# A change to a kernel

A Trainium2 kernel in raw Bass. Each change is traced through the code before it is run; then its result is given, and at the end why.

## The inputs

From the reference program:

~~~python
D_MODEL = 1024
BATCH = 1
SEQ = 512
DEPTH = 1
CTX_LEN = 256
GRID_W = 64
ROPE_THETA = 10000.0
NORM_EPS = 1e-6
Q_BLOCK = 128
A_HEADS = 4
A_HEAD_DIM = 64
A_WIDTH = A_HEADS * 2 * A_HEAD_DIM
B_HEADS = 8
B_NOPE = 64
B_ROPE = 32
B_VDIM = 64
B_Q_RANK = 256
B_KV_RANK = 128
B_WIDTH = B_HEADS * B_VDIM
MIX_WIDTH = A_WIDTH + B_WIDTH
IN_WIDTH = 3 * A_WIDTH + B_Q_RANK + B_KV_RANK + B_ROPE
SPLIT_POINTS = (A_WIDTH, 2 * A_WIDTH, 3 * A_WIDTH, 3 * A_WIDTH + B_Q_RANK,
                3 * A_WIDTH + B_Q_RANK + B_KV_RANK)
FFN_HIDDEN = -(-8 * D_MODEL // (3 * 256)) * 256
DEPTH_2 = 2
HEAD_DIM = 64
A_HEADS_2 = 8
A_KV_HEADS = 2
NB_KH_MAX = 8
NB_KW = 16
C_HEADS = 16
C_KV_HEADS = 2
C_WINDOW = 128
D_FF = 2816
CONV_W = 3
LN_EPS = 1e-5
RMS_EPS = 1e-6
NEG = -1e30
DN_ALPHA = (2 * DEPTH_2) ** 0.25
DN_BETA = (8 * DEPTH_2) ** -0.25
N_EVEN = (DEPTH_2 + 1) // 2
N_ODD = DEPTH_2 // 2
A_Q = A_HEADS_2 * HEAD_DIM
A_KV = A_KV_HEADS * HEAD_DIM
B_W = B_HEADS * HEAD_DIM
def setup_inputs(seed=0):
    out = dict(first_inputs(seed))
    for name, value in second_inputs(seed + 1).items():
        if name != "x":
            out[name + "_2"] = value
    return out
def setup_inputs(seed=0):
    import zlib
    import numpy as np
    out = dict(_drawn_inputs(seed))
    spreads = {}
    factors = {'b_ada': 4.52,
     'q_a_norm': 8.0,
     'kv_a_norm': 8.0,
     'w_q_up': 2.722,
     'diff_lambda': 4.334,
     'diff_subln': 6.333,
     'ctx_2': 5.414,
     'ada_b_2': 5.933,
     'ev_q_gain_2': 8.0,
     'ev_k_gain_2': 8.0,
     'ev_rpb_2': 8.0,
     'od_sink_2': 8.0,
     'ffn_conv_b_2': 8.0}
    for name, (base, spread) in spreads.items():
        noise = np.random.default_rng([zlib.crc32(name.encode()), seed]).standard_normal(out[name].shape)
        drawn = base * np.exp(spread * noise) if base else spread * noise
        out[name] = __import__('jax').numpy.asarray(drawn.astype(out[name].dtype))
    for name, factor in factors.items():
        out[name] = (out[name] * factor).astype(out[name].dtype)
    return out
~~~

## The kernel

This version passes the check below. Parts that the changes do not touch are left out, as marked.

~~~python
import math
from contextlib import ExitStack
import numpy as np
import concourse.bass as bass
from concourse import mybir
F32 = mybir.dt.float32
F32R = mybir.dt.float32r
ALU = mybir.AluOpType
ACT = mybir.ActivationFunctionType
AX = mybir.AxisListType
P = 128
D = 1024
# ... lines 13 to 18 left out
LAT, CTX, ALL = (2, 3, 4, 5), (0, 1), (0, 1, 2, 3, 4, 5)
# ... lines 20 to 42 left out
    def up(self, key=0):
        self.n += self.unit
        self.at[key] = self.n
        return self.sem, self.unit
# ... lines 47 to 51 left out
    def wait_ge(self, sem, value):
        if value > self.had.get(sem.name, 0):
            self.had[sem.name] = value
            self.e.wait_ge(sem, value)
class Count:
    def wait_ge(self, *a, **k):
        return self
# ... lines 59 to 77 left out
class Kit:
    def __init__(self, nc, t, out, ctx):
# ... lines 80 to 87 left out
        for L in (1, 2):
# ... lines 89 to 103 left out
        for L in range(3):
# ... lines 105 to 131 left out
        def sig(name, unit=1):
            s = Sig(ctx.enter_context(nc.semaphore(name)), unit)
            self.sigs.append(s)
            return s
# ... lines 136 to 158 left out
        self.dv_ada = sig("dv_ada")
# ... lines 160 to 184 left out
        self.dv_xl = sig("dv_xl")
# ... lines 186 to 200 left out
        self.ac_whi = sig("ac_whi")
        self.ac_y = sig("ac_y")
        self.ac_gate = sig("ac_gate")
        self.ac_hi = sig("ac_hi")
        self.ac_wohi = sig("ac_wohi")
        self.ac_xh = sig("ac_xh")
        self.ac_end = sig("ac_end")
        self.pl_table = sig("pl_table")
# ... lines 209 to 214 stand in the diff
        self.bank = {}
    def cols(self, name, i=0, n=None):
        a, b = CC[name]
        return self.COLS[:, a + i:(a + i + n) if n else b]
    def rows(self, name):
        return self.ROWS[:, RR[name][0]:RR[name][1]]
    def con(self, name):
        return self.CON[:, KK[name][0]:KK[name][1]]
    def x(self, tt):
        return self.X[:, tt * 1024:(tt + 1) * 1024]
# ... lines 225 to 250 left out
    def out_parts(self, L, i):
        tt = WOUT_TT[L][i]
        return self.split_att[L]["REG"][:, i % 2 * 1024:i % 2 * 1024 + 1024], self.XL[:, tt * 1024:(tt + 1) * 1024]
# ... lines 254 to 259 left out
    def reg(self, L, a, b, c=None):
# ... lines 261 to 299 left out
        for _, tts in GROUPS[L]:
# ... lines 301 to 324 left out
    def result_bank(self, name, q):
        return self.ring_bank(2 * q + 2 if name == "A" else 2 * q) + 1
    def ada_landed(self, i, c):
        return (self.row_block_in if i in ADA_LOAD else self.ada_in)[c % 2]((i, c))
    def ends(self, key):
        return [x(key) for x in (self.pe_end, self.dv_end, self.ac_end, self.pl_end)]
def last_tile(L):
# ... lines 332 to 338 stand in the diff
    [("kva", 1024, 256, LAT + CTX), ("q2", 0, 512, LAT), ("q2", 512, 512, LAT)],
]
UNITS = []
for _ps in PROJ:
    _us = [(pi, kind, tt) for pi, (kind, _, _, tts) in enumerate(_ps) for tt in tts]
    UNITS.append([(u, *x) for u, x in enumerate(_us)])
W_IN = ["w_in", "ev_w_in", "od_w_in"]
W_OUT = ["w_out", "ev_w_out", "od_w_out"]
W_DOWN = ["w_ffn_out", "w_down1", "w_down2"]
WOUT_TT = [LAT, LAT + CTX, LAT]
# ... lines 349 to 362 left out
def turned_by_dve(L, u):
    return u % 2 == 1
def out_order(L):
    rest = range(2, len(WOUT_TT[L]))
    return [(0, 0), (1, 0), (0, 1), (1, 1)] + [(i, n) for i in rest for n in range(2)]
def out_split(L, p):
    i = p - 11 if L == 0 else p // 2 - 2 if p % 2 == 0 else -1
# ... lines 370 to 375 stand in the diff
    return max(u for u, *_ in UNITS[L] if has_turn(L, u))
def sync_program(k, e, w):
    t = k.t
    free = [[] for _ in range(6)]
    ada_free = [[], []]
    count = [0]
    def load(L, slot, key, src, a, b):
# ... lines 383 to 385 left out
    def ada(first, last):
        for i in range(first, last):
            layer, j, _ = ADA[i]
            wa = t["w_ada"] if layer == 0 else t[f"w_ada{layer}"]
            for c in range(8):
                s = count[0] % 2
                count[0] += 1
                for f in ada_free[s]:
                    w.wait_ge(*f)
                e.dma_start(k.ADAW[:, s * 1024:(s + 1) * 1024],
                            wa[c * P:(c + 1) * P, j * 1024:(j + 1) * 1024]).then_inc(*k.ada_in[s].up((i, c)))
                ada_free[s] = [k.dv_ada((i, c, vecs(i)[-1]))]
                yield
            yield
            yield
    def step(bg, n=1):
        for _ in range(n):
            next(bg, None)
    def project(L):
        for pi, (kind, c0, n, tts) in enumerate(PROJ[L]):
# ... lines 406 to 410 left out
    def w_out(L):
        for n in range(2):
            for h in range(2):
                load(L, h, ("wo", L, n), wk(t[W_OUT[L]], 4 * h, 4, 512 * n, 512), 4, 512)
                free[h] = [k.dv_wolo((L, n, h, 1))]
    def ffn(L, bg):
        def fetch(pi):
            q = PLAN[L][pi]
            if q[0] == "up":
                load(L, pi % 2, ("ff", L, pi), t[f"w_up{L}"][q[2]], 8, 256)
            else:
                load(L, pi % 2, ("ff", L, pi), wk(t[W_DOWN[L]], q[3], q[4], 512 * q[2], 512), q[4], 512)
            free[pi % 2] = [k.dv_wlo((L, pi, 1))]
        fetch(0)
# ... lines 425 to 431 stand in the diff
            if hp == 1:
                w.wait_ge(*k.pe_score((1, 23)))
            elif hp > 1:
                w.wait_ge(*k.dv_max((1, 2 * (24 + 6 * (hp - 2) + 5) + h % 2)))
            o = bias_place(h)
            e.dma_start(k.reg(1, o, o + 896), t["nb"][h]).then_inc(*k.nb_in[h % 4].up(h))
    bg = ada(0, 1)
    step(bg)
    for u in range(4):
        load(0, u, ("shift", u), wk(t["w_ada"], 2 * u, 2, 0, 1024), 2, 1024)
        free[u] = [k.pe_shift(u)]
        step(bg)
    step(bg, 100)
    project(0)
    for g in range(2):
        load(0, 2 + 2 * g, ("qup", g), wk(t["w_q_up"], 0, 2, 384 * g, 384), 2, 384)
        free[2 + 2 * g] = [k.pe_proj(("qup", g, 5))]
        load(0, 3 + 2 * g, ("kvup", g), wk(t["w_kv_up"], 0, 1, 512 * g, 512), 1, 512)
        free[3 + 2 * g] = [k.pe_proj(("kvup", g, 5))]
    w_out(0)
    for s in range(2):
        ada_free[s] = [k.dv_ada((3, 6 + s, 0))]
# ... lines 454 to 468 stand in the diff
    freed = [[] for _ in range(8)]
    def take(key):
        b = rot["set"][rot["n"] % len(rot["set"])]
        rot["n"] += 1
        k.bank[key] = b
        for s in freed[b]:
            w.wait_ge(*s)
        return b
    def ada(first, last):
        for i in range(first, last):
            layer, j, _ = ADA[i]
            for _ in range(9):
                yield
            for v in vecs(i):
                a = k.ACC[:, v * 1024:(v + 1) * 1024]
                w.wait_ge(*k.con_in())
                if j in (2, 5):
                    for h in range(2):
                        b = take(("ada", i, v, h))
                        w.wait_ge(*k.dv_ada((i, 7, v)))
                        m = e.matmul(PS[:, b, :], ones, a[:, h * 512:(h + 1) * 512], start=True, stop=True)
                        m.then_inc(*k.pe_ada.up((i, v, h) if h == 0 else (i, v)))
                        freed[b] = [k.dv_g((i, v, h))]
                else:
                    b = take(("ada", i, v))
                    w.wait_ge(*k.dv_ada((i, 7, v)))
                    for c in range(8):
                        m = e.matmul(PS[:, b, c:c + 1], a[:, c * P:(c + 1) * P], ones[:, 0:1], start=True, stop=True)
                    m.then_inc(*k.pe_ada.up((i, v)))
                    freed[b] = [k.dv_mod((layer, v, j))]
            yield
    def step(bg, n=1):
        for _ in range(n):
            next(bg, None)
# ... lines 503 to 544 left out
    def project(L):
        have, late = set(), []
        hh, hl = k.ht(L)
        for pi, (kind, c0, n, tts) in enumerate(PROJ[L]):
            parts = [[x.rearrange("p (a b) -> p a b", a=4) for x in k.weights(L, h, n)] for h in range(2)]
            pairs = unit_pairs(L, pi)
            for pair in pairs:
# ... lines 552 to 557 left out
                for h in range(2):
                    wh, wl = parts[h]
                    for b, (u, _, _, tt) in zip(bs, pair):
                        s = slice(tt * P, (tt + 1) * P)
# ... lines 562 to 710 left out
    def pairs(a, items, bg):
# ... lines 712 to 714 left out
        for n, (p, j) in enumerate(flat):
# ... lines 716 to 718 left out
            if j == 1:
                if n >= 5:
                    a.out_pair(p - 2, 5, items[p - 2]["v"])
                step(bg, ada_steps(p))
# ... lines 723 to 729 left out
    def w_out(L, bg):
        for x in (k.dv_end, k.ac_end, k.pl_end):
            w.wait_ge(*x(("att", L)))
        for i, n in out_order(L):
            tt = WOUT_TT[L][i]
            xh, xl = k.out_parts(L, i)
            b = take(("wo", L, tt, n))
            for c in range(8):
                wh, wl = k.out_weights(L, n, c // 4)
                x = slice(c * P, (c + 1) * P)
                w.wait_ge(*k.ac_xh((L, tt, c // 4)))
# ... lines 741 to 753 stand in the diff
        for gi, (vec, tts) in enumerate(groups):
            for c in range(8):
                b = take(("fx", L, gi, c))
                for i, tt in enumerate(tts):
                    w.wait_ge(*k.mid_ready(L, tt))
                    m = e.transpose(PS[:, b, i * P:(i + 1) * P], k.x(tt)[:, c * P:(c + 1) * P], ident)
                m.then_inc(*k.pe_xt.up(("f", L, gi, c)))
                freed[b] = [k.dv_y(("fx", L, gi, c)) if c % 2 else k.ac_y(("fx", L, gi, c))]
        def up(pi, gi, wh, wl):
            T = len(groups[gi][1]) * P
            def three(b, j, c, first, last):
                h_, l_ = wh[:, c, j * P:(j + 1) * P], wl[:, c, j * P:(j + 1) * P]
                e.matmul(PS[:, b, 0:T], h_, HH[gi][:, c, :], start=first, stop=False)
                e.matmul(PS[:, b, 0:T], h_, HL[gi][:, c, :], start=False, stop=False)
                return e.matmul(PS[:, b, 0:T], l_, HH[gi][:, c, :], start=False, stop=last)
            if pi == 0:
                bs = [take(("up", L, pi, gi, j)) for j in range(2)]
                for c in range(8):
                    w.wait_ge(*k.dv_lo(("fx", L, gi, c)))
                    w.wait_ge(*k.dv_wlo((L, pi, c // 4)))
                    for j in range(2):
                        m = three(bs[j], j, c, c == 0, c == 7)
                        if c == 7:
                            m.then_inc(*k.pe_up.up((L, pi, gi, j)))
            else:
                bs = []
                for j in range(2):
                    bs.append(take(("up", L, pi, gi, j)))
                    for c in range(8):
                        w.wait_ge(*k.dv_wlo((L, pi, c // 4)))
                        m = three(bs[j], j, c, c == 0, c == 7)
                    m.then_inc(*k.pe_up.up((L, pi, gi, j)))
            if L == 0:
                freed[bs[0]], freed[bs[1]] = [k.ac_y((L, pi, gi))], [k.dv_y((L, pi, gi))]
            else:
                freed[bs[0]], freed[bs[1]] = [k.dv_y((L, pi, gi, 0))], [k.dv_y((L, pi, gi, 1))]
        def down(pi, gi, tt, b, c, n, us):
# ... lines 791 to 793 left out
            s = slice((tt - groups[gi][1][0]) * P, (tt - groups[gi][1][0] + 1) * P)
# ... lines 795 to 798 left out
                e.matmul(PS[:, b, :], ah, wh[:, i, :], start=first, stop=False)
                e.matmul(PS[:, b, :], ah, wl[:, i, :], start=False, stop=False)
                m = e.matmul(PS[:, b, :], al, wh[:, i, :], start=False, stop=last)
            return m
        ups = [pi for pi, q in enumerate(plan) if q[0] == "up"]
        for pi, q in enumerate(plan):
            us = chunks[q[1]]
            if q[0] == "up":
# ... lines 807 to 813 stand in the diff
            if g < len(chunks) - 1:
                if c == 0:
                    bs = {tt: take(("down", L, g, h, tt)) for _, tts in groups for tt in tts}
                for gi, (vec, tts) in enumerate(groups):
                    for tt in tts:
                        m = down(pi, gi, tt, bs[tt], c, n, us)
                        if c + n == len(us):
                            m.then_inc(*k.pe_down.up((L, g, h, tt)))
                            freed[bs[tt]] = [k.dv_yg((L, g, h, tt))]
                        elif (gi, tt) == (len(groups) - 1, tts[-1]):
                            m.then_inc(*k.pe_down.up((L, pi)))
            elif h == 1:
                for gi, (vec, tts) in enumerate(groups):
                    for tt in tts:
                        for hh in range(2):
                            b = take(("down", L, g, hh, tt))
# ... lines 830 to 836 stand in the diff
    b = take("shift")
    w.wait_ge(*k.ac_cs())
    for u in range(4):
        w.wait_ge(*k.ring_in[u](("shift", u)))
        v = k.ring(0, u, 2, 1024)
        for i in range(2):
            kk = 2 * u + i
# ... lines 844 to 847 left out
        step(bg)
    freed[b] = [k.dv_mod((0, 1, 0))]
    step(bg, 100)
# ... lines 851 to 854 left out
    bg = ada(1, 4)
    a = PairAtt("A", 0, 6, 2)
    QT, KT, V = k.reg(0, 0, 2048, 4), k.reg(0, 2048, 5120, 4), k.reg(0, 5120, 8192, 6)
    for i in range(16):
        h, tt = i // 4, LAT[i % 4]
# ... lines 860 to 865 left out
        step(bg, i % 2)
# ... lines 867 to 872 left out
    CQT, CKVT, _ = k.latents()
# ... lines 874 to 925 left out
        QB, KB, VB = b_views(k, g)
        for hp in range(2):
            for tt in LAT:
                hs = (2 * hp, 2 * hp + 1)
                items.append({"mm": [full_mm(QB[:, h, (tt - 2) * P:(tt - 1) * P], KB[:, h, :]) for h in hs], "nkt": 6,
                              "v": [lambda i, h=h, VB=VB: VB[:, i, h * 64:(h + 1) * 64] for h in hs]})
    pairs(a, items, bg)
# ... lines 933 to 938 stand in the diff
    for L in (1, 2):
        project(L)
        rot["set"], rot["n"] = [6, 7], 0
        scores_ready(L)
        a = PairAtt(L, L, 4, 4)
        items = layer1_items(k) if L == 1 else layer2_items(k)
# ... lines 945 to 953 stand in the diff
        return 512 * u if u < 2 else (u - 1) % 4 * 1536
    if L == 1:
        if u < 6:
            return 768 * u if u < 2 else 2048 + 768 * (u - 2)
        return (u - 6) % 2 * 3072 if u < 12 else u % 6 * 1024
    return 2048 + 384 * u if u < 6 else (u - 6) % 4 * 1536
def scratch_free(k, L, u):
# ... lines 961 to 990 left out
def turned_to(k, L, u):
    _, pi, kind, tt = UNITS[L][u]
    at, lat = slice(tt * P, (tt + 1) * P), slice((tt - 2) * P, (tt - 1) * P)
# ... lines 994 to 1037 left out
        for tt in LAT:
# ... lines 1039 to 1071 left out
    tts = [tt for _, ts in GROUPS[L] for tt in ts]
# ... lines 1073 to 1087 left out
    pi = ups[i - back]
# ... lines 1089 to 1091 left out
def vector_program(k, e, w):
    PS, X = k.PS, k.X
    def ada(first, last):
        for i in range(first, last):
            layer, j, _ = ADA[i]
            for c in range(8):
                raw = k.ADAW[:, c % 2 * 1024:(c % 2 + 1) * 1024]
                for v in vecs(i):
# ... lines 1100 to 1102 left out
                    if c == 0:
                        if ada_before(i, v) is not None:
                            w.wait_ge(*k.pe_ada((ada_before(i, v), v)))
                        e.tensor_scalar(a, raw, k.CS[:, col:col + 1], None, ALU.mult).then_inc(*k.dv_ada.up((i, c, v)))
                    else:
                        w.wait_ge(*k.dv_ada((i, c - 1, v)))
                        e.scalar_tensor_tensor(out=a, in0=raw, scalar=k.CS[:, col:col + 1], in1=a, op0=ALU.mult,
                                               op1=ALU.add).then_inc(*k.dv_ada.up((i, c, v)))
# ... lines 1111 to 1113 left out
            for v in vecs(i):
                if j in (2, 5):
                    w.wait_ge(*k.gate_in[2 * v + (j == 5)](layer))
                    for h in range(2):
                        g = k.gate(v, j)[:, h * 512:(h + 1) * 512]
                        w.wait_ge(*k.pe_ada((i, v, 0) if h == 0 else (i, v)))
                        e.tensor_tensor(g, g, k.ps(("ada", i, v, h)), ALU.add).then_inc(*k.dv_g.up((i, v, h)))
                else:
                    w.wait_ge(*k.pe_ada((i, v)))
                    e.scalar_tensor_tensor(out=k.mod(layer, v, {0: 0, 1: 1, 3: 2, 4: 3}[j]), in0=k.ps(("ada", i, v))[:, 0:8],
# ... lines 1124 to 1126 left out
    def step(bg, n=1):
        for _ in range(n):
            next(bg, None)
# ... lines 1130 to 1134 left out
    def turn_x(L, vec, tts):
# ... lines 1136 to 1138 left out
        def low(c):
            w.wait_ge(*k.ac_hth((L, vec, c)))
            e.tensor_tensor(hl[:, c, off:off + n], k.turn_place(L, c, n), hh[:, c, off:off + n].bitcast(F32),
                            ALU.subtract).then_inc(*k.dv_htl.up((L, vec, c)))
        for c in range(8):
# ... lines 1144 to 1153 left out
            if c >= 2:
                low(c - 2)
        low(6)
        low(7)
    def split(L, pi, h):
# ... lines 1159 to 1163 left out
        for i, x in enumerate((slice(0, 2 * n), slice(2 * n, 4 * n))):
            w.wait_ge(*k.ac_phi((L, pi, h, i)))
            e.tensor_tensor(lo[:, x], raw[:, x], hi[:, x].bitcast(F32), ALU.subtract).then_inc(*k.dv_plo.up((L, pi, h, i)))
# ... lines 1167 to 1273 left out
        for pi in range(len(PROJ[L])):
# ... lines 1275 to 1324 left out
    def out_weights_low(L, n, h, i):
        hi, lo = k.out_weights(L, n, h)
        x = slice(2 * i, 2 * i + 2)
        w.wait_ge(*k.ac_wohi((L, n, h, i)))
        e.tensor_tensor(lo[:, x, :], k.ring(L, h, 4, 512)[:, x, :], hi[:, x, :].bitcast(F32),
                        ALU.subtract).then_inc(*k.dv_wolo.up((L, n, h, i)))
    def pairs(name, L, bg):
        items = items_of(k, L)
        n = 0
        for p, it in enumerate(items):
            for j in range(2):
                if n >= 3:
                    pt_tail(name, L, n - 3, items[(n - 3) // 2]["nkt"], 5, 3)
                w.wait_ge(*k.pe_score((name, n)))
                largest(name, n, it["nk"])
                if n:
# ... lines 1341 to 1348 stand in the diff
    def packed_pairs(L):
        items = items_of(k, L)
        for p, it in enumerate(items + [None]):
            for n in (2 * p, 2 * p + 1) if it is not None else ():
                S, j = k.scores(L, n), n % 2
                w.wait_ge(*k.pe_score((L, p)))
                low = k.small("att", n)
                if it["bias"]:
# ... lines 1357 to 1362 left out
                    lowest(S[:, 256:768], k.reg(1, o, o + 512), first, low).then_inc(*k.dv_max.up((L, n)))
                elif "sink" in it:
                    nk, sink = it["nkt"] * P, k.sinks()[:, it["sink"][j]:it["sink"][j] + 1]
                    w.wait_ge(*k.pl_table("window"))
                    e.tensor_copy(S[:, nk:nk + 1], sink).then_inc(*k.dv_bias.up((L, n)))
                    w.wait_ge(*k.dv_bias((L, n)))
                    lowest(S[:, 0:nk], it["table"], sink, low).then_inc(*k.dv_max.up((L, n)))
                else:
                    largest(L, n, it["nk"])
            for n in (2 * p, 2 * p + 1):
                if p:
# ... lines 1374 to 1381 stand in the diff
        a, r, nb = (k.small("ln", tt, i) for i in (14, 15, 16))
        for s in ready:
            w.wait_ge(*s)
        e.bn_stats(st[:, 0:6], x[:, 0:512])
        e.bn_stats(st[:, 6:12], x[:, 512:1024]).then_inc(*k.dv_sum.up((key, 0)))
        w.wait_ge(*k.dv_sum((key, 0)))
        e.bn_aggr(ag, st).then_inc(*k.dv_sum.up((key, 1)))
        w.wait_ge(*k.dv_sum((key, 1)))
        variance(key, ag[:, 1:2], a, 1.0, 1e-5)
        root_inverse(key, a, r)
        w.wait_ge(*k.dv_rstd(key))
        e.tensor_scalar(nb, ag[:, 0:1], r, -1.0, ALU.mult, ALU.mult).then_inc(*k.dv_nb.up(key))
        lg = k.ln_gain(stage, L)
        w.wait_ge(*k.ac_ln(key))
        w.wait_ge(*k.lg_in[0]((stage, L)))
        m = e.tensor_tensor(x, x, lg[:, 0:1024], ALU.mult)
        m.then_inc(*k.dv_sub.up(key))
        if tt == last_tile(L):
            w.wait_ge(*k.dv_sub(key))
            w.wait_ge(*k.lg_in[1]((stage, L)))
            e.tensor_tensor(x, x, lg[:, 1024:2048], ALU.add).then_inc(*k.dv_ln.up(key))
    def rms(key, tt, ready, gain=None):
# ... lines 1404 to 1414 left out
    def w_out(L, bg):
        late = None
        def after(tt):
            if L == 0:
                rms(("mid", tt), tt, [k.spilled[tt](0)])
            else:
                layer_norm("a", L, tt, [k.dv_x(("wo", L, tt, 1))])
        def low(i):
            xh, xl = k.out_parts(L, i)
            tt = WOUT_TT[L][i]
            for h in range(2):
                x = slice(h * 512, h * 512 + 512)
                w.wait_ge(*k.ac_xh((L, tt, h)))
# ... lines 1428 to 1438 stand in the diff
                y = k.att[L]["REG"][:, 13568 + 512 * slot:14080 + 512 * slot]
                w.wait_ge(*k.pe_wout((L, tt)))
                for s in k.g_made(L, 2, int(tt < 2)):
                    w.wait_ge(*s)
                if L == 0 and i >= 2:
                    w.wait_ge(*k.pl_x(("wo", 0, WOUT_TT[0][i - 2], n)))
                e.tensor_tensor(y, k.ps(("wo", L, tt, n)), k.G[:, gi * 1024 + n * 512:gi * 1024 + (n + 1) * 512],
                                ALU.mult).then_inc(*k.dv_yg.up(("wo", L, tt, n)))
                if L:
                    w.wait_ge(*k.dv_yg(("wo", L, tt, n)))
                    w.wait_ge(*k.old_in[tt](("wo", L)))
# ... lines 1450 to 1463 stand in the diff
        ups, order = ups_of(L), residuals(L)
        n_ys = 4
        at = {x: i for i, x in enumerate(order)}
        def split_up(pi):
            q = plan[pi]
            a, b = (8, 256) if q[0] == "up" else (q[4], 512)
            raw = k.STG[:, pi % 2 * 2048:pi % 2 * 2048 + a * b]
            hi, lo = (F[n][:, pi % 2 * 2048:pi % 2 * 2048 + a * b] for n in ("WH", "WL"))
            half = (a // 2) * b
            for i, x in enumerate((slice(0, half), slice(half, a * b))):
                w.wait_ge(*k.ac_whi((L, pi, i)))
                e.tensor_tensor(lo[:, x], raw[:, x], hi[:, x].bitcast(F32), ALU.subtract).then_inc(*k.dv_wlo.up((L, pi, i)))
# ... lines 1476 to 1499 left out
        def after(tt):
# ... lines 1501 to 1504 left out
            else:
                layer_norm("f", L, tt, ready)
# ... lines 1507 to 1509 left out
        for gi, (vec, tts) in enumerate(groups):
# ... lines 1511 to 1515 left out
            def low(c):
                y = F["TMP"][:, c % 4 * 512:c % 4 * 512 + T]
                w.wait_ge(*k.ac_hi(("fx", L, gi, c)))
                e.tensor_tensor(HL[gi][:, c, :], y, HH[gi][:, c, :].bitcast(F32), ALU.subtract).then_inc(*k.dv_lo.up(("fx", L, gi, c)))
            for c in range(8):
# ... lines 1521 to 1531 left out
                if c >= 2:
                    low(c - 2)
            low(6)
            low(7)
        late = None
        for pi, q in enumerate(plan):
# ... lines 1538 to 1542 left out
            if q[0] == "up":
                i = ups.index(pi)
                for gi, (vec, tts) in enumerate(groups):
                    T = len(tts) * P
                    ps = [k.ps(("up", L, pi, gi, j)) for j in range(2)]
# ... lines 1548 to 1566 left out
                    e.tensor_tensor(AL[:, lc, :], z, AH[:, lc, :].bitcast(F32), ALU.subtract).then_inc(*k.dv_lo.up((L, pi, gi)))
            else:
# ... lines 1569 to 1572 left out
                            for tt in tts:
                                residual(g, h, tt)
                elif h == 1:
                    for _, tts in groups:
                        for tt in tts:
                            residual(g, 0, tt)
                            if late is not None:
                                after(late)
# ... lines 1581 to 1587 stand in the diff
    bg = ada(0, 1)
    step(bg, 5)
    w.wait_ge(*k.pe_shift(3))
    w.wait_ge(*k.col_in())
    for v in range(2):
        e.tensor_tensor(k.mod(0, v, 0), k.ps("shift")[:, v:16:2], k.cols("ba", 0, 8), ALU.add).then_inc(*k.dv_mod.up((0, v, 0)))
    step(bg, 100)
    LT, lt, lam4 = k.reg(0, 0, 128), k.small("lam", 0, 0, 2), k.rows("lam").rearrange("p (a c b) -> p a c b", a=2, c=2)
# ... lines 1596 to 1600 left out
    e.tensor_tensor(k.NLT[:, 0:1], lt[:, 1:2], lt[:, 0:1], ALU.subtract).then_inc(*k.dv_lam.up("diff"))
# ... lines 1602 to 1613 left out
    bg = ada(1, 4)
    for i in range(18):
# ... lines 1616 to 1624 left out
        if i < 16:
            step(bg, i % 2)
    e.drain().then_inc(*k.dv_end.up("A"))
    ss, sa, sr = (k.small("sub", 0, 16 * i, 16) for i in range(3))
    for i, tt in enumerate(LAT):
# ... lines 1630 to 1636 left out
    for i, tt in enumerate(LAT):
# ... lines 1638 to 1647 left out
            e.tensor_scalar(QB[:, :, i * P:(i + 1) * P], src, S_B, None, ALU.mult).then_inc(*k.dv_turned.up(("up", n)))
        else:
            e.tensor_copy(KB[:, :, (i - 4) * P:(i - 3) * P], src).then_inc(*k.dv_turned.up(("up", n)))
# ... lines 1651 to 1658 left out
                turned_up(n - 1)
            w.wait_ge(*(k.pe_turn(("up", n - 3)) if n >= 3 else k.dv_sum(("cat", 3))))
            w.wait_ge(*k.pe_proj(("qup" if i < 4 else "kvup", g, tt)))
            if i < 4:
                rope(("up", n), ps[:, :, 64:96], 4, "cosb", "sinb", 32, tt, X[:, o + 384:o + 512], X[:, o + 512:o + 640])
            else:
                e.tensor_copy(ov[:, :, 0:64], ps[:, :, 0:64]).then_inc(*k.dv_bank.up(("up", n)))
        turned_up(n)
# ... lines 1667 to 1672 stand in the diff
    for L in (1, 2):
        for s in k.ends(("ff", L - 1)):
            w.wait_ge(*s)
        project(L)
        w.wait_ge(*k.pe_proj((L, UNITS[L][-1][0])))
# ... lines 1678 to 1686 stand in the diff
    def copy(dst, src, scale=None):
        if scale is None:
            return e.activation(dst, src, ACT.Copy)
        return e.activation(dst, src, ACT.Copy, scale=scale)
    def root(key, a):
        w.wait_ge(*k.dv_var(key))
        e.activation(a, a, ACT.Sqrt).then_inc(*k.ac_root.up(key))
    def rms(key, tt, square, ready):
        for s in ready:
            w.wait_ge(*s)
        e.activation(square, k.x(tt), ACT.Square, accum_out=k.small("rms", tt, 0)).then_inc(*k.ac_sq.up(key))
        root(key, k.small("rms", tt, 1))
    def layer_norm(stage, L, tt):
        key, x = (stage, L, tt), k.x(tt)
        root(key, k.small("ln", tt, 14))
        w.wait_ge(*k.dv_nb(key))
        e.activation(x, x, ACT.Identity, bias=k.small("ln", tt, 16), scale=k.small("ln", tt, 15)).then_inc(*k.ac_ln.up(key))
# ... lines 1704 to 1725 left out
    def split(L, pi, h):
# ... lines 1727 to 1732 left out
        for i, x in enumerate((slice(0, 2 * n), slice(2 * n, 4 * n))):
# ... lines 1734 to 1791 left out
        for pi in range(len(PROJ[L])):
# ... lines 1793 to 1811 left out
    def power(name, L, n, nk, at, sign=1.0):
# ... lines 1813 to 1815 left out
    def out_weights_high(L, n, h, i):
        hi, _ = k.out_weights(L, n, h)
        x = slice(2 * i, 2 * i + 2)
# ... lines 1819 to 1822 left out
    def pairs(name, L):
# ... lines 1824 to 1838 left out
        if L:
            for p, it in enumerate(items):
# ... lines 1841 to 1849 left out
                if out_split(L, p):
                    out_weights_high(L, 0, *out_split(L, p))
# ... lines 1852 to 1856 left out
        for p, it in enumerate(items):
# ... lines 1858 to 1865 left out
            if out_split(0, p):
                out_weights_high(0, 0, *out_split(0, p))
# ... lines 1868 to 1872 left out
    def w_out(L):
        def norm(tt):
            if L == 0:
                o = 8192 + 1024 * (tt % 2)
                rms(("mid", tt), tt, k.reg(0, o, o + 1024), [k.pl_x(("wo", 0, tt, n)) for n in range(2)])
            else:
                layer_norm("a", L, tt)
        def high(i):
            xh, _ = k.out_parts(L, i)
            tt = WOUT_TT[L][i]
            if i >= 2:
                w.wait_ge(*k.pe_wout((L, WOUT_TT[L][i - 2])))
            for h in range(2):
                x = slice(h * 512, h * 512 + 512)
                copy(xh[:, x], k.x(tt)[:, x]).then_inc(*k.ac_xh.up((L, tt, h)))
        for s in k.ends(("att", L)):
            w.wait_ge(*s)
        high(0)
        high(1)
        for h in range(2):
            for i in range(2):
                out_weights_high(L, 1, h, i)
        for i, tt in enumerate(WOUT_TT[L]):
            if i + 2 < len(WOUT_TT[L]):
                high(i + 2)
            if i:
                norm(WOUT_TT[L][i - 1])
        norm(WOUT_TT[L][-1])
    def ffn(L):
        F, plan, chunks, groups = k.ff[L], PLAN[L], CHUNKS[L], GROUPS[L]
        HH, _ = k.halves(L)
        ups = ups_of(L)
        def split_up(pi):
# ... lines 1906 to 1910 left out
            w.wait_ge(*(k.pe_wout((L, WOUT_TT[L][-1])) if pi < 2 else k.split_done(L, pi - 2)))
            w.wait_ge(*k.ring_in[pi % 2](("ff", L, pi)))
            for i, x in enumerate((slice(0, half), slice(half, a * b))):
                copy(hi[:, x], raw[:, x]).then_inc(*k.ac_whi.up((L, pi, i)))
        split_up(0)
        for gi, (vec, tts) in enumerate(groups):
# ... lines 1917 to 1938 left out
        for pi, q in enumerate(plan):
# ... lines 1940 to 1952 left out
                        ps = k.ps(("up", L, pi, gi, j))[:, 0:T]
# ... lines 1954 to 1971 left out
            elif q[1] == len(chunks) - 1 and q[2] == 1:
                for _, tts in groups:
                    for tt in tts:
                        if L == 0:
                            rms(("fin", tt), tt, F["LG"][:, 1024:2048], [x_added(k, L, q[1], h, tt) for h in range(2)])
                        else:
                            layer_norm("f", L, tt)
# ... lines 1979 to 1981 left out
    for tt in ALL:
# ... lines 1983 to 1986 left out
    for tt in ALL:
# ... lines 1988 to 2021 left out
    for i, tt in enumerate(LAT):
# ... lines 2023 to 2036 left out
    for tt in LAT:
# ... lines 2038 to 2058 left out
    w_out(0)
    e.drain().then_inc(*k.ac_end.up(("wo", 0)))
    ffn(0)
    e.drain().then_inc(*k.ac_end.up(("ff", 0)))
    for L in (1, 2):
# ... lines 2064 to 2068 left out
        for tt in ALL if L == 1 else LAT:
# ... lines 2070 to 2072 left out
        w_out(L)
        e.drain().then_inc(*k.ac_end.up(("wo", L)))
        ffn(L)
        e.drain().then_inc(*k.ac_end.up(("ff", L)))
def gpsimd_program(k, e, w):
# ... lines 2078 to 2083 left out
    def row_blocks(first, last):
        cells = [(i, c) for i in range(first, last) for c in range(8)]
        for x, (i, c) in enumerate(cells):
            if x >= 2:
                pi, pc = cells[x - 2]
                w.wait_ge(*k.dv_ada((pi, pc, vecs(pi)[-1])))
            layer, j, _ = ADA[i]
            wa = t["w_ada"] if layer == 0 else t[f"w_ada{layer}"]
            e.dma_start(k.ADAW[:, c % 2 * 1024:(c % 2 + 1) * 1024],
                        wa[c * P:(c + 1) * P, j * 1024:(j + 1) * 1024]).then_inc(*k.row_block_in[c % 2].up((i, c)))
            yield
    def step(bg, n=1):
        for _ in range(n):
            next(bg, None)
# ... lines 2098 to 2117 left out
        for pi in range(len(PROJ[L])):
# ... lines 2119 to 2140 left out
    def layer_norm(stage, L, tt):
        if tt == last_tile(L):
            return
        x = k.x(tt)
        w.wait_ge(*k.dv_sub((stage, L, tt)))
        w.wait_ge(*k.lg_in[1]((stage, L)))
        e.tensor_tensor(x, x, k.ln_gain(stage, L)[:, 1024:2048], ALU.add).then_inc(*k.pl_x.up((stage, L, tt)))
    def w_out(L, blocks):
        for s in k.ends(("att", L)):
            w.wait_ge(*s)
        if L:
            gains("a", L)
        old = [k.reg(L, 2048 + i * 1024, 3072 + i * 1024) for i in range(len(WOUT_TT[L]))]
        for i, tt in enumerate(WOUT_TT[L]):
            if L:
                w.wait_ge(*k.spilled[tt](L) if tt in LAT or L == 1 else k.spilled[tt](1))
# ... lines 2157 to 2165 stand in the diff
                w.wait_ge(*k.pl_x(("wo", 0, tt, n)))
            e.dma_start(t["spill"][tt], k.x(tt)).then_inc(*k.spilled[tt].up(0))
        for i, tt in enumerate(LAT):
            y = [k.reg(0, 13568 + 512 * ((2 * i + n) % 4), 14080 + 512 * ((2 * i + n) % 4)) for n in range(2)]
            w.wait_ge(*k.old_in[tt](("wo", 0)))
            for n in range(2):
                w.wait_ge(*k.dv_yg(("wo", 0, tt, n)))
                e.tensor_tensor(k.x(tt)[:, n * 512:(n + 1) * 512], old[i][:, n * 512:(n + 1) * 512], y[n],
                                ALU.add).then_inc(*k.pl_x.up(("wo", 0, tt, n)))
            if i:
# ... lines 2176 to 2182 stand in the diff
        for s in k.ends(("wo", L)):
            w.wait_ge(*s)
        if L != 1:
            gains("f", L)
        if L < 2:
            for v in range(2 if L == 0 else 1):
                gate_bias(L + 1, 2, v, [])
        if L == 0:
# ... lines 2191 to 2206 left out
        def after(tt):
            if L:
                layer_norm("f", L, tt)
            if L == 2:
                w.wait_ge(*k.ln_ready("f", 2, tt))
                e.dma_start(k.out[(tt - 2) * P:(tt - 1) * P, :], k.x(tt)).then_inc(*k.out_st[tt - 2].up())
        late = None
        for pi, q in enumerate(plan):
            if q[0] == "up":
                for gi, (vec, tts) in enumerate(groups if L else ()):
                    T, i = len(tts) * P, ups.index(pi)
                    y = [F["TMP"][:, tmp_place(L, i, gi, j) * 512:tmp_place(L, i, gi, j) * 512 + T] for j in range(2)]
# ... lines 2219 to 2224 stand in the diff
            else:
                _, g, h, c0, n = q
                if g < len(chunks) - 1:
                    if c0 + n == chunks[g][-1] + 1:
                        for _, tts in groups:
                            for tt in tts:
                                residual(g, h, tt)
                elif h == 1:
# ... lines 2233 to 2243 left out
    for c in (6, 7):
        w.wait_ge(*k.dv_ada((0, c, 1)))
    blocks = row_blocks(1, 4)
    step(blocks, 10)
# ... lines 2248 to 2253 left out
        if i < 4:
            w.wait_ge(*k.dv_rope(("up", n)))
            e.tensor_tensor(ov[:, :, 64:96], heads(X[:, o + 384:o + 512], 4), heads(X[:, o + 512:o + 640], 4),
                            ALU.add).then_inc(*k.pl_rope.up(("up", n)))
        else:
            w.wait_ge(*(k.pe_turn(("up", n - 3)) if n >= 3 else k.dv_sum(("cat", 3))))
            e.tensor_copy(ov[:, :, 64:96], bc_mid(KR[:, i - 4, :], 4)).then_inc(*k.pl_kr.up(("up", n)))
    step(blocks, 8)
# ... lines 2262 to 2268 stand in the diff
            w.wait_ge(*s)
        for tt in ALL if L == 1 else LAT:
            w.wait_ge(*k.x_ready(L, tt))
            e.dma_start(t["spill"][tt], k.x(tt)).then_inc(*k.spilled[tt].up(L))
        if L == 2:
            windows()
        project(L)
        w.wait_ge(*k.pe_proj((L, UNITS[L][-1][0])))
        if L == 1:
# ... lines 2278 to 2289 stand in the diff
def build(nc, t, out):
    ctx = ExitStack()
    with ctx:
        k = Kit(nc, t, out, ctx)
        for program in (tensor_program, sync_program, scalar_program, vector_program, gpsimd_program):
            program(k, Count(), Waits(Count()))
        for s in k.sigs:
            s.n, s.counting = 0, False
# ... lines 2298 to 2353 left out
def kernel(**inputs):
# ... lines 2355 to 2371 left out
    feed = {
# ... lines 2373 to 2375 left out
        "w_kv_up": a["w_kv_up"][0], "w_out": a["w_out"][0], "w_up0": up_blocks(a["w_ffn_in"][0]),
# ... lines 2377 to 2393 left out
~~~

## The check

Each version is built for the chip and then run in the instruction-level simulator with its race detector on. The run must end, and the outputs must be finite and agree with the reference within bounds. A version can fail by a data race, a semaphore race, a deadlock, NaN or inf, wrong values, a read of memory that it has not written, or a refusal by the build. The simulator fills memory that was never written with NaN and refuses most reads of bytes that still belong to an earlier tile.

## Change 1, to the kernel above

~~~diff
--- before.py
+++ after.py
@@ -209,6 +209,7 @@
         self.pl_rope = sig("pl_rope")
         self.pl_kr = sig("pl_kr")
         self.pl_x = sig("pl_x")
+        self.pl_xl = sig("pl_xl")
         self.pl_gate = sig("pl_gate")
         self.pl_end = sig("pl_end")
         self.ident, self.ones = self.con("ident"), self.con("ones")
@@ -332,7 +333,7 @@
     return 1 if L == 1 else 5
 ADA = ([(0, 1, True), (0, 2, False), (0, 3, False), (0, 4, False), (0, 5, False)] + [(1, j, True) for j in range(6)]
        + [(2, 0, True), (2, 1, True)] + [(2, j, False) for j in range(2, 6)])
-ADA_LOAD = (1, 2, 3, 10, 16)
+ADA_LOAD = (1, 2, 3, 10)
 PROJ = [
     [("k", 512, 512, ALL), ("b", 1792, 160, CTX), ("b", 1536, 416, LAT), ("q", 0, 512, LAT), ("v", 1024, 512, ALL)],
     [("kva", 512, 256, ALL), ("qa", 0, 512, ALL), ("kb", 1280, 512, ALL), ("qb", 768, 512, ALL), ("vb", 1792, 512, ALL)],
@@ -370,6 +371,8 @@
     return (i // 2, i % 2) if 0 <= i < 4 else None
 def ada_steps(p):
     return 2 if p == 0 else 1 if p <= 10 else 0
+def ffn_steps(L, pi):
+    return (2, 3, 0)[pi] if L == 1 and pi < 3 else 2
 def has_turn(L, u):
     return UNITS[L][u][2] not in ("v", "vb")
 def last_turn(L):
@@ -425,7 +428,7 @@
         for pi in range(len(PLAN[L])):
             if pi + 1 < len(PLAN[L]):
                 fetch(pi + 1)
-            step(bg, 2)
+            step(bg, 0 if L == 1 and pi < 2 else 2)
         step(bg, 100)
     def neighbourhood(hp):
         for h in (2 * hp, 2 * hp + 1):
@@ -454,15 +457,15 @@
     ffn(0, ada(4, 10))
     for L in (1, 2):
         project(L)
-        for s in range(2):
-            ada_free[s] = [k.dv_ada((10, 6 + s, 1))]
         if L == 1:
+            for s in range(2):
+                ada_free[s] = [k.dv_ada((10, 6 + s, 1))]
             neighbourhood(0)
         w_out(L)
         if L == 1:
             for hp in range(1, 4):
                 neighbourhood(hp)
-        ffn(L, ada(11, 16) if L == 1 else iter(()))
+        ffn(L, ada(11, 16) if L == 1 else ada(16, 17))
 def tensor_program(k, e, w):
     PS, ident, ones = k.PS, k.ident, k.ones
     rot = {"set": list(range(8)), "n": 0}
@@ -741,13 +744,12 @@
                 w.wait_ge(*k.dv_wolo((L, n, c // 4, c % 4 // 2)))
                 e.matmul(PS[:, b, :], xh[:, x], wh[:, c % 4, :], start=c == 0, stop=False)
                 e.matmul(PS[:, b, :], xh[:, x], wl[:, c % 4, :], start=False, stop=False)
-                w.wait_ge(*k.dv_xl((L, tt, c // 4)))
+                w.wait_ge(*(k.pl_xl if L == 1 else k.dv_xl)((L, tt, c // 4)))
                 m = e.matmul(PS[:, b, :], xl[:, x], wh[:, c % 4, :], start=False, stop=c == 7)
             m.then_inc(*k.pe_wout.up((L, tt) if n else (L, tt, 0)))
             freed[b] = [k.dv_yg(("wo", L, tt, n))]
             if n:
-                step(bg, 3)
-        step(bg, 100)
+                step(bg, 3 if L == 0 else int(i < 5))
     def ffn(L, bg):
         F, plan, chunks, groups = k.ff[L], PLAN[L], CHUNKS[L], GROUPS[L]
         HH, HL = k.halves(L)
@@ -807,7 +809,7 @@
                 wh, wl = k.split(L, pi)
                 for gi in range(len(groups)):
                     up(pi, gi, wh, wl)
-                step(bg, 2)
+                step(bg, ffn_steps(L, pi))
                 continue
             _, g, h, c0, n = q
             c = c0 - us[0]
@@ -830,7 +832,7 @@
                             m = down(pi - 1 + hh, gi, tt, b, 0, n, us)
                             m.then_inc(*k.pe_down.up((L, g, hh, tt)))
                             freed[b] = [k.dv_yg((L, g, hh, tt))]
-            step(bg, 2)
+            step(bg, ffn_steps(L, pi))
         step(bg, 100)
     bg = ada(0, 1)
     step(bg)
@@ -933,6 +935,7 @@
     rot["set"], rot["n"] = list(range(8)), 0
     e.drain().then_inc(*k.pe_end.up(("att", 0)))
     w_out(0, bg)
+    step(bg, 100)
     e.drain().then_inc(*k.pe_end.up(("wo", 0)))
     ffn(0, ada(4, 10))
     e.drain().then_inc(*k.pe_end.up(("ff", 0)))
@@ -945,9 +948,10 @@
         packed_pairs(a, items)
         rot["set"], rot["n"] = list(range(8)), 0
         e.drain().then_inc(*k.pe_end.up(("att", L)))
-        w_out(L, ada(10, 11) if L == 1 else ada(16, 17))
+        bg = ada(10, 16) if L == 1 else ada(16, 17)
+        w_out(L, bg if L == 1 else iter(()))
         e.drain().then_inc(*k.pe_end.up(("wo", L)))
-        ffn(L, ada(11, 16) if L == 1 else iter(()))
+        ffn(L, bg)
         e.drain().then_inc(*k.pe_end.up(("ff", L)))
 def scratch(L, u):
     if L == 0:
@@ -1341,8 +1345,8 @@
                     normal(name, L, n - 1, items[(n - 1) // 2]["nk"], 5)
                 n += 1
             step(bg, ada_steps(p))
-            if out_split(0, p):
-                out_weights_low(0, 0, *out_split(0, p))
+            if out_split(0, p - 1):
+                out_weights_low(0, 0, *out_split(0, p - 1))
         normal(name, L, n - 1, items[-1]["nk"], 5)
         for i in (n - 3, n - 2, n - 1):
             pt_tail(name, L, i, items[i // 2]["nkt"], 5, 3)
@@ -1374,8 +1378,8 @@
                     pt_tail(L, L, n - 2, items[p - 1]["nkt"], 4, 4)
                 if it is not None:
                     normal(L, L, n, it["nk"], 4)
-            if out_split(L, p):
-                out_weights_low(L, 0, *out_split(L, p))
+            if out_split(L, p - 1):
+                out_weights_low(L, 0, *out_split(L, p - 1))
     def layer_norm(stage, L, tt, ready):
         key, x = (stage, L, tt), k.x(tt)
         st, ag = k.small("ln", tt, 0, 12), k.small("ln", tt, 12, 2)
@@ -1428,11 +1432,14 @@
                 e.tensor_tensor(xl[:, x], k.x(tt)[:, x], xh[:, x].bitcast(F32), ALU.subtract).then_inc(*k.dv_xl.up((L, tt, h)))
         for s in k.ends(("att", L)):
             w.wait_ge(*s)
-        low(0)
-        low(1)
+        if L != 1:
+            low(0)
+            low(1)
         for h in range(2):
             for i in range(2):
                 out_weights_low(L, 1, h, i)
+        if L == 0:
+            step(bg, 4)
         for i, tt in enumerate(WOUT_TT[L]):
             for n in range(2):
                 gi, slot = 0 if tt >= 2 else 2, (2 * i + n) % 4
@@ -1450,14 +1457,13 @@
                     old = k.reg(L, 2048 + i * 1024 + n * 512, 2560 + i * 1024 + n * 512)
                     e.scalar_tensor_tensor(out=k.x(tt)[:, n * 512:(n + 1) * 512], in0=old, scalar=ALPHA, in1=y, op0=ALU.mult,
                                            op1=ALU.add).then_inc(*k.dv_x.up(("wo", L, tt, n)))
-            if i + 2 < len(WOUT_TT[L]):
+            if L != 1 and i + 2 < len(WOUT_TT[L]):
                 low(i + 2)
             if late is not None:
                 after(late)
             late = tt
-            step(bg, 3)
+            step(bg, 2 if L == 0 else int(i < 5))
         after(late)
-        step(bg, 100)
     def ffn(L, bg):
         F, plan, chunks, groups = k.ff[L], PLAN[L], CHUNKS[L], GROUPS[L]
         HH, HL = k.halves(L)
@@ -1581,7 +1587,7 @@
                             residual(g, 1, tt)
                             late = tt
                     after(late)
-            step(bg, 2)
+            step(bg, ffn_steps(L, pi))
         step(bg, 100)
     for tt in ALL:
         rms(("x", tt), tt, [])
@@ -1667,6 +1673,7 @@
     pairs("B", 0, bg)
     e.drain().then_inc(*k.dv_end.up(("att", 0)))
     w_out(0, bg)
+    step(bg, 100)
     e.drain().then_inc(*k.dv_end.up(("wo", 0)))
     ffn(0, ada(4, 10))
     e.drain().then_inc(*k.dv_end.up(("ff", 0)))
@@ -1678,9 +1685,10 @@
         w.wait_ge(*k.row_in())
         packed_pairs(L)
         e.drain().then_inc(*k.dv_end.up(("att", L)))
-        w_out(L, ada(10, 11) if L == 1 else ada(16, 17))
+        bg = ada(10, 16) if L == 1 else ada(16, 17)
+        w_out(L, bg if L == 1 else iter(()))
         e.drain().then_inc(*k.dv_end.up(("wo", L)))
-        ffn(L, ada(11, 16) if L == 1 else iter(()))
+        ffn(L, bg)
         e.drain().then_inc(*k.dv_end.up(("ff", L)))
 def scalar_program(k, e, w):
     t, PS, X = k.t, k.PS, k.X
@@ -2157,9 +2165,23 @@
             src = t["x"][(tt - 2) * P:(tt - 1) * P, :] if L == 0 else t["spill"][tt]
             e.dma_start(old[i], src).then_inc(*k.old_in[tt].up(("wo", L)))
         if L:
-            for tt in WOUT_TT[L]:
-                step(blocks, 3)
-                layer_norm("a", L, tt)
+            tts = WOUT_TT[L]
+            def low(i):
+                xh, xl = k.out_parts(L, i)
+                for h in range(2):
+                    x = slice(h * 512, h * 512 + 512)
+                    w.wait_ge(*k.ac_xh((L, tts[i], h)))
+                    e.tensor_tensor(xl[:, x], k.x(tts[i])[:, x], xh[:, x].bitcast(F32),
+                                    ALU.subtract).then_inc(*k.pl_xl.up((L, tts[i], h)))
+            if L == 1:
+                low(0)
+                low(1)
+            for i in range(len(tts)):
+                if L == 1 and i + 2 < len(tts):
+                    low(i + 2)
+                if i:
+                    layer_norm("a", L, tts[i - 1])
+                step(blocks, int(i < 5))
             return
         def spill(tt):
             for n in range(2):
@@ -2176,7 +2198,7 @@
                 spill(LAT[i - 1])
             step(blocks, 2)
         spill(LAT[-1])
-    def ffn(L):
+    def ffn(L, blocks):
         F, plan, chunks, groups = k.ff[L], PLAN[L], CHUNKS[L], GROUPS[L]
         ups, at = ups_of(L), {x: i for i, x in enumerate(residuals(L))}
         n_ys = 4
@@ -2219,6 +2241,7 @@
                     w.wait_ge(*k.ac_gate((L, pi, gi)))
                     w.wait_ge(*k.dv_y((L, pi, gi, 0)))
                     e.tensor_tensor(y[1], y[1], y[0], ALU.mult).then_inc(*k.pl_gate.up((L, pi, gi)))
+                step(blocks)
                 if L == 1 and pi == ups[-1]:
                     w.wait_ge(*k.pe_up((1, pi, 1, 1)))
                     gains("f", 1)
@@ -2262,7 +2285,7 @@
     e.drain().then_inc(*k.pl_end.up(("att", 0)))
     w_out(0, blocks)
     e.drain().then_inc(*k.pl_end.up(("wo", 0)))
-    ffn(0)
+    ffn(0, iter(()))
     e.drain().then_inc(*k.pl_end.up(("ff", 0)))
     for L in (1, 2):
         for s in k.ends(("ff", L - 1)):
@@ -2278,12 +2301,12 @@
             e.memset(k.LOW[:, 0:256], 0.0).then_inc(*k.pl_table.up("zero"))
         for v in range(2 if L == 1 else 1):
             gate_bias(L, 5, v, [])
-        blocks = row_blocks(10, 11) if L == 1 else row_blocks(16, 17)
+        blocks = row_blocks(10, 11) if L == 1 else iter(())
         step(blocks, 2)
         e.drain().then_inc(*k.pl_end.up(("att", L)))
         w_out(L, blocks)
         e.drain().then_inc(*k.pl_end.up(("wo", L)))
-        ffn(L)
+        ffn(L, blocks)
         e.drain().then_inc(*k.pl_end.up(("ff", L)))
     for s in k.out_st:
         w.wait_ge(*s())
~~~

### Trace

1. Hunks in order.
 - New semaphore `pl_xl`; `ADA_LOAD` loses 16; new `ffn_steps` gives (2, 3, 0) for the first three parts of layer 1.
 - Sync: `ffn` steps 0 for `pi < 2` in layer 1, `ada_free` is reset only for L 1, and block 16 is loaded in `ffn(2)`.
 - Tensor: `w_out` waits `pl_xl` for L 1; its steps become 3 (L 0) or `int(i < 5)`; `step(bg, 100)` moves out of `w_out`; one `bg = ada(10, 16)` spans `w_out` and `ffn`.
 - Vector: `out_weights_low` comes one pair later; `low` is skipped for L 1; for L 0 there is a new `step(bg, 4)` ahead of the tile loop, then 2 per tile.
 - Pool: makes XL for L 1, norms shift by one tile, row-block steps become 1 per tile, and `ffn` takes `blocks`.

2. Block 16: does its loader match its wait? `ada_landed` picks `ada_in` once 16 is outside `ADA_LOAD`. Sync raises `ada_in[s]` in `ada(16, 17)`, and Pool's L 2 generator is `iter(())`. Its first two loads wait on the `ada_free` left by block 15. One loader, one name: closed.

3. Pool's `low` in layer 1. Tiles are 2,3,4,5,0,1. It waits `ac_xh((1, tt, h))`, reads x and xh, and writes XL at column tt*1024 in SBUF, legal for Pool. Could ScalarE overwrite xh, or VectorE overwrite x, under that read? `high(i + 2)` waits `pe_wout` of tile i, and VectorE waits `pe_wout((L, tt))` before writing x. TensorE's last matmuls of that tile come after its wait on `pl_xl((1, tt, c // 4))`. Both overwrites are therefore ordered after Pool's read. Pool also waits all `ends(("att", 1))` first.

4. Pool's norms: indices 0..4 for L 1 and 0..2 for L 2. The omitted last tiles are `last_tile` = 1 and 5, for which `layer_norm` returned anyway. Nothing is lost.

5. Layer 1 row blocks, 8 cells. Two are issued before attention and five in `w_out` (cells 2..6). Cell j+2 waits for VectorE's chunk j, stepped after tile j, while `low(j + 2)` is issued before that wait. VectorE chunk j needs cell j, issued two iterations earlier. Acyclic. Cell 7 is issued in `ffn` at part 0. Is that step inside the gi loop, where it would hold back group 1's gate? Its indentation is that of `for gi`, so both gates precede it. It waits `dv_ada((10, 5, 1))`, in VectorE's two steps after part 0. Closes.

6. Tensor and Vector in layer 1: 5 + 2 + 3 = 10 steps, the length of one block in TensorE's `ada` (9 yields, then the matmuls and a yield). Sync's first two loads of block 11, at part 2, wait chunks 6 and 7 of block 10, stepped by VectorE at parts 0 and 1. At part 3 Sync waits VectorE's part 3 steps, after having fetched part 4. VectorE's look-ahead lines are left out; with two staging slots a look-ahead of one part is covered.

7. Now L 0. Which VectorE steps are spent before `w_out(0)`? `bg = ada(1, 4)`: `step(bg, i % 2)` for i < 16 gives 8. `pairs("B", 0, bg)` has 2*2*4 = 16 items; `ada_steps` gives 2 for p 0 and 1 for p 1..10, so 12. Total 20, two blocks of 10 (the yields of VectorE's `ada` are partly left out; Sync and TensorE both use 10 per block, and VectorE must keep pace with them). Blocks 1 and 2 have had all their chunks, and block 3's chunk 0 comes in step 21.

8. Which cells has Pool issued by then? `row_blocks(1, 4)` has 24. `step(blocks, 10)` and `step(blocks, 8)` give 18, cells 0..17; cells 16 and 17 are block 3, chunks 0 and 1. Could a left-out step have issued cell 18 earlier? Cell 18 waits `dv_ada((3, 0, ...))`, VectorE's step 21. That follows `k.ends(("att", 0))`, which includes Pool's own `pl_end`. Pool cannot pass cell 18 before its drain, so 18 is also the ceiling.

9. VectorE in `w_out(0)` after the change: the ends, `low(0)`, `low(1)`, four `out_weights_low`, then `step(bg, 4)`. Steps 21 and 22 are chunks 0 and 1, landed. Steps 23 and 24 are chunks 2 and 3, which need cells 18 and 19. The landing wait itself is in left-out lines, but `ada_landed` is the name made for it and the chunk reads ADAW.

10. When does Pool issue cell 18? In `w_out(0)` it loads the old tiles, then enters the LAT loop. At i = 0 it does `w.wait_ge(*k.dv_yg(("wo", 0, tt, n)))` for tt = 2, n = 0 and 1, the two additions, and only then `step(blocks, 2)`. The printed lines hold no earlier step in this function. `dv_yg(("wo", 0, 2, 0))` is raised by VectorE inside the tile loop, after `step(bg, 4)`.

11. The cycle: VectorE at step 23 waits for cell 18; Pool waits for `dv_yg` of tile 2 before issuing cell 18; that increment is later in VectorE's stream. The Trainium skill states each engine runs its own instruction stream and meets others only through semaphores, and VectorE's queue is strict FIFO, so nothing passes the blocked instruction. In the earlier form the first steps came after tile 0's products, so Pool was released first.

12. Could a different yield count remove it? With 11 yields per VectorE block, step 24 would reach only chunk 1 and the cycle would vanish. TensorE's `ada` uses 10; in `ffn(0)`, with 2 steps per part, an 11-step VectorE block would make TensorE's fourth block (step 40) wait for VectorE step 41 in the next part. By the fifth block (step 50 against step 52) that next part needs TensorE again. The 20-step budget and the 5 + 2 + 3 both point to 10. Some doubt stays, as those yields are not printed.

13. Remaining places: `out_split(..., p - 1)` in VectorE delays the low halves by one pair. Splits for L 0 occur at p 11..14, now 12..15 of 16 items, all covered; for L 1 and 2 at p 4, 6, 8, 10, taken at 5..11, and `packed_pairs` runs one extra trip, so none is dropped with 11 or more items.

14. Weighing: the layer 1 rearrangement holds together. The new `step(bg, 4)` in layer 0 asks for two chunks whose loads wait behind VectorE's own later output, on every schedule. The forecast is a deadlock in `w_out(0)`, with the unprinted yields as the main uncertainty.

Verdict before the run: it deadlocks (chance of passing: 27 in 100).

### Result

The version deadlocked.

~~~text
DeadlockException: Deadlock detected!
simulate(): machine quiescent with 42 timeline(s) still parked — deadlock:
  core 0 I-108: parked on SemWait { wait: SyncWait { sync_type: semaphore, id: 161, ant_name: Some("dv_ada"), wait_mode: sem_ge_imm, wait_value: Some(39), wait_reg: None }, receive_overhead_ns: 0 }
  core 0 I-12356: parked on SemWait { wait: SyncWait { sync_type: semaphore, id: 187, ant_name: Some("dv_xl"), wait_mode: sem_ge_imm, wait_value: Some(5), wait_reg: None }, receive_overhead_ns: 29 }
~~~

## Trying a fix

Steps 10 and 11 found it. `dv_ada` 39 is chunk 6 of block 3, awaited by Sync; `dv_xl` 5 is `(0, 4, 0)`, awaited by TensorE. VectorE reaches neither. Pool must issue cells 18 and 19 before its tile loop, which keeps `step(bg, 4)`.

~~~diff
--- before.py
+++ after.py
@@ -2188,4 +2188,5 @@
                 w.wait_ge(*k.pl_x(("wo", 0, tt, n)))
             e.dma_start(t["spill"][tt], k.x(tt)).then_inc(*k.spilled[tt].up(0))
+        step(blocks, 2)
         for i, tt in enumerate(LAT):
             y = [k.reg(0, 13568 + 512 * ((2 * i + n) % 4), 14080 + 512 * ((2 * i + n) % 4)) for n in range(2)]
~~~

Cells 18 and 19 wait only for chunks 0 and 1, which VectorE makes from landed cells. Cells 20 to 23 then follow tiles 0 and 1, where chunks 4 to 7 need them. VectorE's step 30 now comes after tile 2 and waits for TensorE's step after tile 3, whose inputs exist by then. The risks are the unprinted yields and a fault in layer 1 or 2 that the first deadlock hid. Chance of passing: 77 in 100.

The patched version passed the check.

The run confirms that issuing two row-block cells ahead of Pool's LAT loop ends the deadlock, with all of change 1 kept; it does not prove each hunk alone, and the patched version was not run on a chip. The patch cures the fault and gives up no part of the change. By the same count, `step(bg, 2)` in place of `step(bg, 4)` would also end this cycle, but it would take back part of the change. The step counts rest on left-out yields.

## Why change 1 failed

The deciding rule comes from the code, with the skill pages' in-order VectorE queue: no wait may depend, through another engine, on a later increment of its own stream. Before the change VectorE took its three steps after each tile's products, so Pool was already free to make the additions and issue the next two cells. A chip would hang too.

The trace in hindsight. The forecast was right, and steps 9 to 11 decided it. Steps 7 and 12 inferred VectorE's ten steps per block, and step 9 the landing wait, from left-out lines. The two printed waits belong to Sync and TensorE; those of VectorE and Pool are not shown, so the cycle itself is read from the code. The result supports the inferences: neither printed wait is met, and the patched version, which only issues two cells earlier, passes. Step 5's look at layer 1 and step 6's conclusion that the look-ahead is covered are borne out in the simulator by the patched version, which keeps those lines.

To carry over. When background steps on one engine are moved ahead of a loop, count the chunks they consume against the loads the feeding engine has issued by then, and check whether the next load waits, directly or through another engine, for something that the first engine does only after those steps.
